# A change to a kernel

A Trainium2 kernel in raw Bass. Each change is traced through the code before it is run; then its result is given, and at the end why.

## The inputs

From the reference program:

~~~python
D_MODEL = 1024
BATCH = 1
SEQ = 256
DEPTH = 2
CHUNK = 64
N_MIXERS = 3
ROPE_THETA = 500000.0
EPS = 1e-6
NEG = -1e30
SWA_HEADS = 16
SWA_KV_HEADS = 2
SWA_HEAD_DIM = 64
SWA_WINDOW = 128
SWA_WINDOW_CHUNKS = SWA_WINDOW // CHUNK
SWA_ROT_DIM = SWA_HEAD_DIM // 4
SWA_QKV_DIM = (SWA_HEADS + 2 * SWA_KV_HEADS) * SWA_HEAD_DIM
SSM_D_INNER = 2 * D_MODEL
SSM_HEAD_DIM = 64
SSM_HEADS = SSM_D_INNER // SSM_HEAD_DIM
SSM_GROUPS = 8
SSM_STATE = 128
SSM_CONV = 4
SSM_BLOCK = CHUNK
SSM_CONV_DIM = SSM_D_INNER + 2 * SSM_GROUPS * SSM_STATE
SSM_IN_DIM = SSM_D_INNER + SSM_CONV_DIM + SSM_HEADS
MLA_HEADS = 16
MLA_Q_RANK = 768
MLA_KV_RANK = 256
MLA_NOPE_DIM = 64
MLA_ROPE_DIM = 32
MLA_V_DIM = 64
MLA_Q_BLOCK = 128
MLA_DOWN_DIM = MLA_Q_RANK + MLA_KV_RANK + MLA_ROPE_DIM
D_FF = 3584
N_EXPERTS = 8
TOP_K = 2
kernel_name = 'hybrid_swa_ssd_mla_moe_trunk'
~~~

The reference program's inputs, by name, type and shape:

~~~text
x: float32 [1, 256, 1024]
positions: int32 [1, 256]
ln_mix: float32 [2, 1024]
ln_ffn: float32 [2, 1024]
ln_final: float32 [1024]
swa_w_qkv: float32 [1, 1024, 1280]
swa_b_qkv: float32 [1, 1280]
swa_sinks: float32 [1, 16]
swa_w_o: float32 [1, 1024, 1024]
ssm_w_in: float32 [1, 1024, 6176]
ssm_conv_w: float32 [1, 4, 4096]
ssm_conv_b: float32 [1, 4096]
ssm_dt_bias: float32 [1, 32]
ssm_a_log: float32 [1, 32]
ssm_d: float32 [1, 32]
ssm_norm: float32 [1, 2048]
ssm_w_out: float32 [1, 2048, 1024]
mla_w_down: float32 [0, 1024, 1056]
mla_q_norm: float32 [0, 768]
mla_kv_norm: float32 [0, 256]
mla_w_uq: float32 [0, 768, 1536]
mla_w_ukv: float32 [0, 256, 2048]
mla_w_o: float32 [0, 1024, 1024]
ffn_w_gu: float32 [1, 1024, 7168]
ffn_w_down: float32 [1, 3584, 1024]
moe_w_router: float32 [1, 1024, 8]
moe_w_gu: float32 [1, 8, 1024, 7168]
moe_w_down: float32 [1, 8, 3584, 1024]
~~~

## The kernel

This version passes the check below. Parts that the changes do not touch are left out, as marked.

~~~python
import math
from contextlib import ExitStack
import numpy as np
import concourse.bass as bass
from concourse import mybir
ALU = mybir.AluOpType
ACT = mybir.ActivationFunctionType
F32 = mybir.dt.float32
F32R = mybir.dt.float32r
I32 = mybir.dt.int32
AXX = mybir.AxisListType.X
P = 128
T = 256
TT = T // P
D = 1024
# ... lines 16 to 18 left out
HEADS, KV, HD = 16, 2, 64
# ... lines 20 to 24 left out
FF = 3584
KF = FF // P
NJ = FF // 512
DI = 2 * D
KI = DI // P
G, REP, N = 8, 4, 128
SH = G * REP
CONV = 4
CT = (DI + 2 * G * N) // P
# ... lines 34 to 39 left out
def build(nc, x, positions, ln_mix, ln_ffn, ln_final, swa_w_qkv, swa_b_qkv, swa_sinks, swa_w_o,
# ... lines 41 to 45 left out
    def sem(name):
        return ctx.enter_context(nc.semaphore(name))
    with ctx:
# ... lines 49 to 72 left out
        FDN0 = FGU0 + 4 * NJ
        Z0 = FDN0 + KF // 2
        GR0, SO0, MOE0 = Z0 + 8, Z0 + 8 + 2 * G, Z0 + 8 + 2 * G + KI // 2
# ... lines 76 to 79 left out
        slot_loaded = [sem(f"slot_loaded{r}") for r in range(RING)]
        hi_ready = sem("hi_ready")
        lo_ready = sem("lo_ready")
        chunk_used = sem("chunk_used")
        def loads_until(n):
            return sum(16 * len(stream[m]) for m in range(n % RING, n + 1, RING))
        slot_base = [loads_until(MOE0 - RING + r) for r in range(RING)]
        def chunk(n, w):
            return tuple(v[:, n % SPLIT, 0:SLOT // w * w].rearrange("p (k n) -> p k n", n=w)
                         for v in (w_hi, w_lo))
        h = sb("h", [P, TT, D])
        xs = sb("xs", [P, TT, D])
        hT = sb("hT", [P, KD, T])
        hT_hi = sb("hT_hi", [P, KD, T], F32R)
        hT_lo = sb("hT_lo", [P, KD, T], F32R)
        ident = sb("ident", [P, P])
        tri = sb("tri", [P, P])
# ... lines 97 to 103 left out
        vT = sb("vT", [P, P])
        cwT = sb("cwT", [P, CONV, CT])
        sinks_in = sb("sinks_in", [P, HEADS])
        sinks = sb("sinks", [P, HEADS])
        dtb = sb("dtb", [P, SH])
        alog = sb("alog", [P, SH])
        dsk = sb("dsk", [P, SH])
        dtw = sb("dtw", [P, KD, SH])
        rw = sb("rw", [P, KD, E])
        pos_i = sb("pos_i", [P, TT], I32)
        st = sb("st", [P, 5, 8])
        trig = sb("trig", [P, 4, TT, 2 * NF])
# ... lines 116 to 121 stand in the diff
        passes_i = sb("passes_i", [P, 1], I32)
        def phase(**shapes):
            with ExitStack() as held:
                return [held.enter_context(nc.sbuf_tensor(name, [P, *s[0]], s[1]))[:] for name, s in shapes.items()]
        qkv, kd, qT, kT, vmid, prob, pT, oT_hi = phase(
            qkv=((TT, QKV), F32), kd=((TT, KV, 2, HD), F32), qT=((PAIRS, T), F32), kT=((KV, T), F32),
            vmid=((KV * HD,), F32), prob=((TT, HEADS, P), F32), pT=((HEADS, P), F32),
            oT_hi=((PAIRS, T), F32R))
        oT_lo, = phase(oT_lo=((PAIRS, T), F32R))
        brow = prob[:].rearrange("p a b c -> p (a b c)")[:, 0:QKV]
        rtmp = pT[:].rearrange("p a b -> p (a b)")[:, 0:4 * (HEADS + KV) * NF]
        vecs = pT[:, 8]
        cwr = pT[:, 9]
# ... lines 135 to 144 stand in the diff
            gselT=((TT, P), F32), yg=((D,), F32), gfin=((D,), F32), cmp8=((2, TT, E * E), F32))
        bank = [ctx.enter_context(nc.psum_tensor(f"bank{i}", [P, 512], F32)) for i in range(8)]
        def place_of(head):
            return (head % 2) * PAIRS + head // 2
        x_loaded, pos_loaded, vec_loaded, bc_loaded, bias_loaded, dtw_loaded = map(
            sem, ("x_loaded", "pos_loaded", "vec_loaded", "bc_loaded", "bias_loaded", "dtw_loaded"))
        const_ready, vec_T, vec_sb = map(sem, ("const_ready", "vec_T", "vec_sb"))
        sq_done, var_done, sqrt_done, xs_done, xT_mm, hT_done, h_done = map(
            sem, ("sq_done", "var_done", "sqrt_done", "xs_done", "xT_mm", "hT_done", "h_done"))
        angle_done, trig_done, qkv_mm, qkv_sb, rope_done, qkT_mm, qkT_sb, s_mm, sm_sub, sm_exp = map(
            sem, ("angle_done", "trig_done", "qkv_mm", "qkv_sb", "rope_done", "qkT_mm", "qkT_sb", "s_mm",
                  "sm_sub", "sm_exp"))
        p_ready, pT_mm, pT_sb, o_mm, o_sb, wo_mm = map(
            sem, ("p_ready", "pT_mm", "pT_sb", "o_mm", "o_sb", "wo_mm"))
        f_gate, f_up, f_silu, f_h, f_T, f_Tsb = map(
            sem, ("f_gate", "f_up", "f_silu", "f_h", "f_T", "f_Tsb"))
        c_dt, c_nabs, c_e, c_u1, c_ln, c_ea, c_dtA, c_acol, c_z, c_zs = map(
            sem, ("c_dt", "c_nabs", "c_e", "c_u1", "c_ln", "c_ea", "c_dtA", "c_acol", "c_z", "c_zs"))
# ... lines 163 to 170 stand in the diff
            m_add = map(sem, ("m_S", "m_gath", "m_xg", "m_gs", "m_gt", "m_gtsb", "m_silu",
                              "m_h", "m_T", "m_Tsb", "m_y", "m_ysb", "m_comb", "m_add"))
# ... lines 173 to 180 stand in the diff
            for a, src in ((0, ln_mix), (16, ln_ffn), (32, ssm_norm), (48, ssm_conv_b)):
                rows = src.rearrange("l (k p) -> (l k) p", p=P)
                sp.dma_start(vecs[a:a + rows.shape[0], :], rows).then_inc(vec_loaded, 16)
            sp.dma_start(cwr, ssm_conv_w[0].rearrange("j (k p) -> (j k) p", p=P)).then_inc(vec_loaded, 16)
            for t in range(TT):
                sp.dma_start(pos_i[:, t:t + 1], positions[0, t * P:(t + 1) * P].unsqueeze(1)
                             ).then_inc(pos_loaded, 16)
            for n, pieces in enumerate(stream):
# ... lines 189 to 198 left out
            with sp.Fori(0, passes, E) as first:
                with sp.Fori(0, E) as e:
                    for c in range(LAYER_CHUNKS):
                        sp.wait_ge(lo_ready, (first + e) * LAYER_CHUNKS + (MOE0 + c - RING + 1))
                        if c < 4 * NJ:
                            src = block_of(moe_w_gu[0, e], (c % 2) * 4, 4, (c // 2 % 2) * FF + (c // 4) * 512, 512)
                        else:
                            src = block_of(moe_w_down[0, e], 2 * (c - 4 * NJ), 2, 0, D)
                        dst = ring[:, c % RING, :].rearrange("p (k n) -> p k n", n=512 if c < 4 * NJ else D)
                        sp.dma_start(dst, src).then_inc(slot_loaded[c % RING], 16)
            for c in range(AHEAD):
                sp.wait_ge(lo_ready, passes * LAYER_CHUNKS + (MOE0 + c - RING + 1))
# ... lines 211 to 213 left out
            sp.dma_start(out[0].rearrange("(t p) d -> p t d", p=P), xs[:]).then_inc(out_stored, 16)
            sp.wait_ge(out_stored, 16)
        @block.gpsimd
        def _(pool_e):
# ... lines 218 to 240 left out
            pool_e.dma_start(dtw[:], block_of(ssm_w_in[0], 0, KD, C0 + G * N, SH)).then_inc(dtw_loaded, 16)
        @block.scalar
        def _(act):
            act.dma_start(h[:], x[0].rearrange("(t p) d -> p t d", p=P)).then_inc(x_loaded, 16)
            def norm(q, ready, at_least):
                act.wait_ge(ready, at_least)
                for t in range(TT):
                    act.activation(xs[:, t, :], h[:, t, :], ACT.Square,
                                   accum_out=st[:, q, t:t + 1]).then_inc(sq_done, 1)
                act.wait_ge(var_done, q + 1)
                act.activation(st[:, q, 4:6], st[:, q, 2:4], ACT.Sqrt).then_inc(sqrt_done, 1)
            split = [0]
            def ahead(n):
                while split[0] <= min(n, MOE0 - 1):
                    m = split[0]
                    act.wait_ge(slot_loaded[m % RING], loads_until(m))
                    if m >= SPLIT:
                        act.wait_ge(chunk_used, m - SPLIT + 1)
                    w = sum(p[3] * p[1] for p in stream[m])
                    act.activation(w_hi[:, m % SPLIT, 0:w], ring[:, m % RING, 0:w], ACT.Copy).then_inc(hi_ready, 1)
                    split[0] += 1
            def norm_hi(q):
                for i in range(4):
                    act.wait_ge(hT_done, 4 * q + i + 1)
                    part = (slice(None), slice((i % 2) * 4, (i % 2) * 4 + 4), slice((i // 2) * P, (i // 2 + 1) * P))
                    act.activation(hT_hi[part], hT[part], ACT.Copy).then_inc(hT_his, 1)
# ... lines 267 to 271 left out
            for n, w in enumerate((512, 512, 256)):
                for t in range(TT):
                    ahead(QKV0 + 2 * n + 3)
                    act.wait_ge(*((qkv_mm, n + 1), (chunk_used, QKV0 + 2 * n + 2))[t])
                    act.activation(qkv[:, t, 512 * n:512 * n + w], bank[3 * t + n][:, 0:w],
                                   ACT.Copy).then_inc(qkv_sb, 1)
            for t in range(TT):
                for i in range(3):
# ... lines 280 to 282 left out
                    act.activation(dst, bank[3 * t + i][:, 0:w * P].rearrange("p (a b) -> p a b", b=P),
                                   ACT.Copy).then_inc(qkT_sb, 1)
            for t in range(TT):
                act.wait_ge(sm_sub, t + 1)
                act.activation(prob[:, t], prob[:, t], ACT.Exp)
                act.activation(sm[:, t, 2], sm[:, t, 2], ACT.Exp).then_inc(sm_exp, 1)
            for t in range(TT):
                if t == 1:
                    act.wait_ge(o_mm, 1)
                for i in range(4):
                    act.wait_ge(pT_mm, 4 * t + i + 1)
                    act.activation(pT[:, 4 * i:4 * i + 4, :], bank[4 * t + i][:].rearrange("p (a b) -> p a b", b=P),
                                   ACT.Copy).then_inc(pT_sb, 1)
                act.wait_ge(o_mm, t + 1)
                for i in range(2):
                    act.activation(oT_hi[:, 4 * i:4 * i + 4, t * P:(t + 1) * P],
                                   bank[2 * t + i][:].rearrange("p (a b) -> p a b", b=P),
                                   ACT.Copy).then_inc(o_sb, 1)
            ahead(WO0 + 5)
            norm(1, h_done, 4)
            ahead(FGU0 + 2)
            norm_hi(1)
            for j in range(NJ + 1):
                for b in range(TT):
                    if j < NJ:
                        ahead(FGU0 + 4 * j + 3)
                        act.wait_ge(*((f_gate, j + 1), (chunk_used, FGU0 + 4 * j + 2))[b])
                        if j >= 1:
                            act.wait_ge(f_h, 2 * (j - 1) + b + 1)
                        act.activation(f_sg[:, b], bank[b][:], ACT.Silu).then_inc(f_silu, 1)
                    else:
                        ahead(FDN0 + 1)
                if j >= 1:
                    for b in range(TT):
                        act.wait_ge(f_T, 2 * (j - 1) + b + 1)
                        act.activation(f_hT_hi[:, 4 * (j - 1):4 * j, b * P:(b + 1) * P],
                                       bank[4 + b][:].rearrange("p (a b) -> p a b", b=P),
                                       ACT.Copy).then_inc(f_This, 1)
            ahead(Z0)
            norm(2, h_done, 8)
            ahead(Z0 + 2)
            norm_hi(2)
            act.wait_ge(bc_loaded, 5 * 16)
            act.activation(dts[:, 5, 0:SH], alog[:], ACT.Exp).then_inc(c_ea, 1)
            act.wait_ge(c_nabs, 1)
            act.activation(dts[:, 2], dts[:, 1], ACT.Exp).then_inc(c_e, 1)
            act.wait_ge(c_u1, 1)
            act.activation(dts[:, 4], dts[:, 3], ACT.Ln).then_inc(c_ln, 1)
            for n in range(4):
                for t in range(TT):
# ... lines 333 to 345 stand in the diff
                                       ACT.Copy).then_inc(c_u, 1)
# ... lines 347 to 368 stand in the diff
                act.activation(xs_hi[:, t], xs[:, t], ACT.Copy).then_inc(xs_his, 1)
            act.dma_start(gfin, ln_final.partition_broadcast(P)).then_inc(gain_loaded, 16)
            act.wait_ge(r_max, 1)
            act.activation(rt[:, 2], rt[:, 1], ACT.Exp).then_inc(r_exp, 1)
            act.wait_ge(r_passes, 1)
            passes = act.value_load(passes_i[0:1, 0:1], min_val=E, max_val=2 * E)
            def gathered(at):
                for k in range(KD):
                    if k % 4 == 0:
                        act.wait_ge(m_gath, at * 2 + (k // 4 + 1))
                    ins = act.activation(xgT_hi[:, k], bank[6 + k // 4][:, (k % 4) * P:(k % 4 + 1) * P], ACT.Copy,
                                         scale=vT[:, 24 + k:25 + k])
                ins.then_inc(m_xghi, 1)
            gathered(0)
            act.sem_inc(m_silu, 1)
            def ahead_e(at, a, b):
                for c in range(a, min(b, LAYER_CHUNKS)):
                    act.wait_ge(slot_loaded[c % RING], at * (LAYER_CHUNKS // RING * 16)
                                + (slot_base[c % RING] + 16 * (c // RING + 1)))
                    act.wait_ge(chunk_used, at * LAYER_CHUNKS + (MOE0 + c - SPLIT + 1))
                    act.activation(w_hi[:, c % SPLIT], ring[:, c % RING], ACT.Copy).then_inc(hi_ready, 1)
            ahead_e(0, 0, AHEAD)
            with act.Fori(0, passes) as it:
                for j in range(NJ):
                    ahead_e(it, max(4 * j, AHEAD), 4 * j + 4)
                    act.wait_ge(chunk_used, it * LAYER_CHUNKS + (MOE0 + 4 * j + 2))
                    act.wait_ge(m_h, it * NJ + (1 + j))
                    act.activation(m_sg[:, 0], bank[0][:], ACT.Silu).then_inc(m_silu, 1)
                    if j >= 1:
                        act.wait_ge(m_T, it * NJ + (1 + j))
                        act.activation(m_hT_hi[:, 4 * (j - 1):4 * j, :],
                                       bank[4 + (j - 1) % 2][:].rearrange("p (a b) -> p a b", b=P),
                                       ACT.Copy).then_inc(m_This, 1)
# ... lines 402 to 405 left out
                act.activation(m_hT_hi[:, KF - 4:KF, :], bank[4 + (NJ - 1) % 2][:].rearrange("p (a b) -> p a b", b=P),
                               ACT.Copy).then_inc(m_This, 1)
                ahead_e(it, 6 * NJ - 1, 6 * NJ)
                ahead_e(it + 1, 0, AHEAD)
                for i in range(2):
                    act.wait_ge(*((m_y, it + 1), (chunk_used, it * LAYER_CHUNKS + (MOE0 + LAYER_CHUNKS)))[i])
                    act.activation(yg[:, 512 * i:512 * (i + 1)], bank[2 + i][:], ACT.Copy).then_inc(m_ysb, 1)
            act.wait_ge(var_done, 5)
            act.activation(st[:, 4, 4:6], st[:, 4, 2:4], ACT.Sqrt).then_inc(sqrt_done, 1)
        @block.tensor
        def _(pe):
            def product(o, stat, mov, start, stop):
                pe.matmul(o, stat[0], mov[0], start=start, stop=False)
                pe.matmul(o, stat[0], mov[1], start=False, stop=False)
                return pe.matmul(o, stat[1], mov[0], start=False, stop=stop)
            def part(pair, *at):
                return tuple(v[(slice(None), *at)] for v in pair)
            def have(n):
                pe.wait_ge(lo_ready, n + 1)
# ... lines 425 to 428 left out
            pe.transpose(bank[0][:, P:2 * P], cwr[:], ident[:]).then_inc(vec_T, 1)
# ... lines 430 to 440 left out
            pe.wait_ge(hT_los, 4)
            for n, w in enumerate((512, 512, 256)):
# ... lines 443 to 445 left out
                for half in range(2):
                    have(QKV0 + 2 * n + half)
                    wv = part(chunk(QKV0 + 2 * n + half, w), slice(0, 4))
                    for t in range(TT):
# ... lines 450 to 453 left out
                        if t == 1 or half == 1:
                            ins.then_inc((qkv_mm, chunk_used)[t], 1)
# ... lines 456 to 498 left out
            def times_1024(n, stat, outs, done):
                for half in range(2):
                    have(n + half)
                    wv = chunk(n + half, 512)
                    for t in range(TT):
                        for k in range(4):
                            ins = product(outs[t], part(stat, 4 * half + k, slice(t * P, (t + 1) * P)),
                                          part(wv, k), half == 0 and k == 0, half == 1 and k == 3)
                        if t == 1 or half == 1:
                            ins.then_inc((done, chunk_used)[t], 1)
            pe.wait_ge(o_los, 4)
# ... lines 510 to 512 left out
            pe.wait_ge(hT_los, 8)
            def f_transposes(j):
                for b in range(TT):
                    pe.wait_ge(f_h, 2 * j + b + 1)
                    if j >= 1:
                        pe.wait_ge(f_Tsb, 2 * (j - 1) + b + 1)
                    for a in range(4):
                        ins = pe.transpose(bank[4 + b][:, a * P:(a + 1) * P], f_hh[:, b, a * P:(a + 1) * P],
                                           ident[:])
                    ins.then_inc(f_T, 1)
            for j in range(NJ):
                for gu, done in ((0, f_gate), (1, f_up)):
                    if j >= 1:
                        pe.wait_ge((f_silu, f_h)[gu], 2 * j)
                    times_1024(FGU0 + 4 * j + 2 * gu, hTs, [bank[2 * gu + b][:] for b in range(TT)], done)
# ... lines 528 to 546 stand in the diff
            for t in range(TT):
                for k in range(KD):
                    ins = pe.matmul(bank[6][:, t * SH:(t + 1) * SH], hT[:, k, t * P:(t + 1) * P], dtw[:, k, :],
                                    start=(k == 0), stop=(k == KD - 1))
            ins.then_inc(c_dt, 1)
            pe.wait_ge(hT_los, 12)
            for n in range(4):
                if n >= 2:
                    pe.wait_ge(c_zs, 2 * n - 2)
                times_1024(Z0 + 2 * n, hTs, [bank[(2 * n + t) % 4][:] for t in range(TT)], c_z)
            pe.wait_ge(c_dtA, 1)
            dtA = dts[:, 8].rearrange("p (t h) -> p t h", t=TT)
            pe.matmul(bank[7][:, 0:SH], tri[:], dtA[:, 0, :], start=True, stop=True)
# ... lines 560 to 565 stand in the diff
                        pe.wait_ge(c_u, 2 * s)
                    for half in range(2):
                        have(GR0 + 2 * s + half)
                        wv = chunk(GR0 + 2 * s + half, 512)
                        for i in range(4):
                            for k in range(4):
                                ins = product(bank[i // 2][:, (i % 2) * T:(i % 2 + 1) * T],
                                              part(wv, k, slice(i * P, (i + 1) * P)), part(hTs, 4 * half + k),
                                              half == 0 and k == 0 and i % 2 == 0,
# ... lines 575 to 580 stand in the diff
                    if g >= 1:
                        pe.wait_ge(c_yadd, g)
                    for r in range(REP):
# ... lines 584 to 598 stand in the diff
                                            dtA[:, t, g * REP + r:g * REP + r + 1].to_broadcast([P, P]), tri[:],
                                            start=True, stop=True)
                    ins.then_inc(c_abc, 1)
                    pe.wait_ge(c_xc, 4 * (g + 1))
                    if g >= 1:
                        pe.wait_ge(c_xd, 2 * g)
                    for t in range(TT):
                        for i in range(2):
                            ins = pe.transpose(bank[2][:, t * T + i * P:t * T + (i + 1) * P],
                                               XC[:, i, t * P:(t + 1) * P], ident[:])
                    ins.then_inc(c_xT, 1)
# ... lines 610 to 628 stand in the diff
            for t in range(TT):
                for k in range(KD):
                    ins = pe.matmul(bank[0][:, t * E:(t + 1) * E], hT[:, k, t * P:(t + 1) * P], rw[:, k, :],
                                    start=(k == 0), stop=(k == KD - 1))
            ins.then_inc(r_logit, 1)
            pe.wait_ge(r_sel, 1)
            chosen = rt[:, 5].rearrange("p (t e) -> p t e", t=TT)
# ... lines 636 to 665 left out
            with pe.Fori(0, passes) as it:
                def have_e(c):
                    pe.wait_ge(lo_ready, it * LAYER_CHUNKS + (MOE0 + c + 1))
# ... lines 669 to 676 left out
                for j in range(NJ):
                    for gu in range(2):
# ... lines 679 to 681 left out
                        for half in range(2):
                            c = 4 * j + 2 * gu + half
                            have_e(c)
                            wv = chunk(c, 512)
# ... lines 686 to 688 left out
                            ins.then_inc(chunk_used, 1)
# ... lines 690 to 693 left out
                for c in range(2 * NJ):
# ... lines 695 to 702 left out
                    wv = chunk(4 * NJ + c, D)
# ... lines 704 to 711 left out
                    ins.then_inc(chunk_used, 1)
            combine(passes)
        @block.vector
        def _(dve):
            def root(q, n, src, var, rooted, v_inc, rooted_at):
                s, v, r, i, u = (src[:, 2 * a:2 * a + 2] for a in (0, 1, 2, 3, 0))
                dve.tensor_scalar(v, s, 1.0 / n, EPS, ALU.mult, ALU.add).then_inc(var, v_inc)
# ... lines 719 to 730 left out
            def norm(q, gain_at):
                dve.wait_ge(sq_done, 2 * q + 2)
                i = root(q, D, st[:, q], var_done, sqrt_done, 1, q + 1)
                for t in range(TT):
                    dve.tensor_scalar(xs[:, t, :], h[:, t, :], i[:, t:t + 1], None, ALU.mult).then_inc(xs_done, 1)
# ... lines 736 to 746 left out
            def norm_lo(q, i):
                dve.wait_ge(hT_his, 4 * q + i + 1)
                part = (slice(None), slice((i % 2) * 4, (i % 2) * 4 + 4), slice((i // 2) * P, (i // 2 + 1) * P))
                dve.tensor_tensor(hT_lo[part], hT[part], hT_hi[part].bitcast(F32), ALU.subtract).then_inc(hT_los, 1)
            split = [0]
            def ahead(n):
                while split[0] <= min(n, MOE0 - 1):
                    m = split[0]
                    dve.wait_ge(hi_ready, m + 1)
                    w = sum(p[3] * p[1] for p in stream[m])
                    dve.tensor_tensor(w_lo[:, m % SPLIT, 0:w], ring[:, m % RING, 0:w],
                                      w_hi[:, m % SPLIT, 0:w].bitcast(F32), ALU.subtract).then_inc(lo_ready, 1)
                    split[0] += 1
            dve.wait_ge(vec_T, 1)
            dve.tensor_copy(vT[:, 0:80], bank[0][:, 0:80])
            dve.tensor_copy(cwT[:].rearrange("p a b -> p (a b)"), bank[0][:, P:2 * P]).then_inc(vec_sb, 1)
# ... lines 763 to 780 left out
            for bits in (5, 13, 21, 60):
                part = float(np.float32(left)) if bits == 60 else math.floor(left * 2.0 ** bits) / 2.0 ** bits
# ... lines 783 to 812 left out
            scale = HD ** -0.5
# ... lines 814 to 844 left out
            for t in range(TT):
                for i in range(2):
                    dve.wait_ge(o_sb, 2 * t + i + 1)
                    part = (slice(None), slice(4 * i, 4 * i + 4), slice(t * P, (t + 1) * P))
                    dve.tensor_tensor(oT_lo[part], bank[2 * t + i][:].rearrange("p (a b) -> p a b", b=P),
                                      oT_hi[part].bitcast(F32), ALU.subtract).then_inc(o_los, 1)
            for n in range(2):
                ahead(WO0 + 2 * n + 3)
                for t in range(TT):
                    dve.wait_ge(*((wo_mm, n + 1), (chunk_used, WO0 + 2 * n + 2))[t])
                    hh = h[:, t, 512 * n:512 * (n + 1)]
                    dve.tensor_tensor(hh, hh, bank[4 + 2 * n + t][:], ALU.add).then_inc(h_done, 1)
            norm(1, 16)
            def f_lo(j):
                for b in range(TT):
                    dve.wait_ge(f_This, 2 * j + b + 1)
                    part = (slice(None), slice(4 * j, 4 * j + 4), slice(b * P, (b + 1) * P))
                    dve.tensor_tensor(f_hT_lo[part], bank[4 + b][:].rearrange("p (a b) -> p a b", b=P),
                                      f_hT_hi[part].bitcast(F32), ALU.subtract).then_inc(f_Tsb, 1)
            for j in range(NJ):
# ... lines 865 to 868 left out
                for b in range(TT):
                    dve.wait_ge(*((f_up, j + 1), (chunk_used, FGU0 + 4 * j + 4))[b])
# ... lines 871 to 876 left out
            dve.wait_ge(chunk_used, FDN0 + KF // 2)
            for t in range(TT):
                for i in range(2):
                    hh = h[:, t, 512 * i:512 * (i + 1)]
                    dve.tensor_tensor(hh, hh, bank[2 * t + i][:], ALU.add).then_inc(h_done, 1)
            norm(2, 8)
            ahead(Z0 + 2)
            dve.memset(U[:, :, 0:3], 0.0).then_inc(c_pad, 1)
            dve.wait_ge(c_dt, 1)
            v2 = [dts[:, i] for i in range(12)]
            by_t = [dts[:, i].rearrange("p (t h) -> p t h", t=TT) for i in range(12)]
            dve.tensor_tensor(by_t[0], bank[6][:, 0:2 * SH].rearrange("p (t h) -> p t h", t=TT),
                              dtb[:].unsqueeze(1).to_broadcast([P, TT, SH]), ALU.add)
# ... lines 890 to 894 left out
            dve.tensor_scalar(v2[3], v2[2], 1.0, None, ALU.add).then_inc(c_u1, 1)
            dve.drain()
            dve.tensor_scalar(v2[6], v2[3], -1.0, None, ALU.add)
# ... lines 898 to 900 left out
            dve.tensor_tensor(v2[6], v2[6], v2[7], ALU.add)
# ... lines 902 to 907 left out
            dve.tensor_tensor(v2[6], v2[6], v2[7], ALU.add)
# ... lines 909 to 911 left out
            dve.scalar_tensor_tensor(v2[9], v2[0], 0.0, v2[6], ALU.max, ALU.add)
            dve.wait_ge(c_ea, 1)
            dve.drain()
            dve.scalar_tensor_tensor(by_t[8], by_t[9], -1.0,
                                     dts[:, 5, 0:SH].unsqueeze(1).to_broadcast([P, TT, SH]), ALU.mult,
# ... lines 917 to 961 stand in the diff
                    if g >= 1:
                        dve.wait_ge(c_y, g)
                    for t in range(TT):
                        xt = bank[2][:, t * T:(t + 1) * T].rearrange("p (r c) -> p r c", r=REP)
# ... lines 966 to 1015 stand in the diff
                dve.tensor_tensor(xs_lo[:, t], xs[:, t], xs_hi[:, t].bitcast(F32), ALU.subtract).then_inc(xs_los, 1)
            r2 = [rt[:, i] for i in range(16)]
            r3 = [rt[:, i].rearrange("p (t e) -> p t e", t=TT) for i in range(16)]
            dve.wait_ge(r_logit, 1)
            dve.tensor_copy(r2[0], bank[0][:, 0:TT * E])
            dve.drain()
            dve.tensor_reduce(rt[:, 7, 0:TT], r3[0], AXX, ALU.max)
            c = [cmp8[:, i].rearrange("p t (e j) -> p t e j", e=E) for i in range(2)]
            lj = r3[0].unsqueeze(2).to_broadcast([P, TT, E, E])
            le = r3[0].unsqueeze(3).to_broadcast([P, TT, E, E])
# ... lines 1026 to 1028 left out
            dve.tensor_tensor(c[1], c[1], jlt[:].unsqueeze(1).to_broadcast([P, TT, E, E]), ALU.mult)
            dve.drain()
            dve.tensor_tensor(c[0], c[0], c[1], ALU.add)
            dve.drain()
            dve.tensor_reduce(r3[3], c[0], AXX, ALU.add)
            dve.drain()
            dve.tensor_scalar(r2[5], r2[3], 1.5, None, ALU.is_lt).then_inc(r_sel, 1)
            dve.tensor_tensor(r3[1], r3[0], rt[:, 7, 0:TT].unsqueeze(2).to_broadcast([P, TT, E]),
                              ALU.subtract).then_inc(r_max, 1)
# ... lines 1038 to 1041 left out
            dve.tensor_reduce(rt[:, 8, 0:TT], r3[4], AXX, ALU.add)
            dve.drain()
            dve.reciprocal(rt[:, 8, 0:TT], rt[:, 8, 0:TT])
# ... lines 1045 to 1048 left out
            for i in range(2):
                dve.tensor_tensor(gate17[:, :, i * E:(i + 1) * E], r3[4],
                                  rt[:, 8, 0:TT].unsqueeze(2).to_broadcast([P, TT, E]), ALU.mult)
# ... lines 1052 to 1060 left out
            dve.tensor_scalar(passes_i[:], rt[:, 9, 1:2], float(E), None, ALU.add).then_inc(r_passes, 1)
# ... lines 1062 to 1072 left out
            def gathered_lo(at):
                dve.wait_ge(m_xghi, at + 1)
# ... lines 1075 to 1080 left out
            def ahead_e(at, a, b):
                for c in range(a, b):
                    dve.wait_ge(hi_ready, at * LAYER_CHUNKS + (MOE0 + c + 1))
                    dve.tensor_tensor(w_lo[:, c % SPLIT], ring[:, c % RING], w_hi[:, c % SPLIT].bitcast(F32),
                                      ALU.subtract).then_inc(lo_ready, 1)
            def add(at):
                for t in range(TT):
                    dve.wait_ge(m_comb, at * 2 + (t + 1))
                    for i in range(2):
                        hh = h[:, t, 512 * i:512 * (i + 1)]
# ... lines 1091 to 1093 left out
            with dve.Fori(0, passes) as it:
                def m_lo(j):
                    dve.wait_ge(m_This, it * NJ + (j + 1))
                    dve.tensor_tensor(m_hT_lo[:, 4 * j:4 * j + 4, :],
                                      bank[4 + j % 2][:].rearrange("p (a b) -> p a b", b=P),
                                      m_hT_hi[:, 4 * j:4 * j + 4, :].bitcast(F32), ALU.subtract).then_inc(m_Tsb, 1)
# ... lines 1100 to 1110 left out
                for j in range(NJ):
# ... lines 1112 to 1117 left out
                    dve.wait_ge(chunk_used, it * LAYER_CHUNKS + (MOE0 + 4 * j + 4))
# ... lines 1119 to 1127 left out
                dve.tensor_copy(gselT[:].rearrange("p a b -> p (a b)"), bank[0][:, 0:T]).then_inc(m_gtsb, 1)
# ... lines 1129 to 1132 left out
            for t in range(TT):
                dve.scalar_tensor_tensor(xs[:, t], h[:, t], 1.0, h[:, t], ALU.mult, ALU.mult,
                                         accum_out=st[:, 4, t:t + 1])
# ... lines 1136 to 1157 left out
~~~

## The check

Each version is built for the chip and then run in the instruction-level simulator with its race detector on. The run must end, and the outputs must be finite and agree with the reference within bounds. A version can fail by a data race, a semaphore race, a deadlock, NaN or inf, wrong values, a read of memory that it has not written, or a refusal by the build. The simulator fills memory that was never written with NaN and refuses most reads of bytes that still belong to an earlier tile.

## Change 1, to the kernel above

~~~diff
--- before.py
+++ after.py
@@ -116,6 +116,7 @@
         sm = sb("sm", [P, TT, 4, HEADS])
         dts = sb("dts", [P, 12, 2 * SH])
         rt = sb("rt", [P, 16, TT * E])
+        acol = dts[:, 10:12].rearrange("p a b -> p (a b)")
         flag = sb("flag", [P, 1])
         place17 = sb("place17", [P, TT, 2 * E + 1])
         gate17 = sb("gate17", [P, TT, 2 * E + 1])
@@ -135,10 +136,10 @@
         f_hT_hi, f_hT_lo = phase(f_hT_hi=((KF, T), F32R), f_hT_lo=((KF, T), F32R))
         f_sg, f_hh = xs[:, 0].rearrange("p (t n) -> p t n", t=TT), xs[:, 1].rearrange("p (t n) -> p t n", t=TT)
         z, y, U, acc, XC, Xdt, arg, M, CBm = phase(
-            z=((TT, DI), F32), y=((TT, DI), F32), U=((4, T + 3), F32), acc=((4, T), F32), XC=((4, T), F32),
+            z=((G, TT, 256), F32), y=((G, TT, 256), F32), U=((4, T + 3), F32), acc=((4, T), F32), XC=((4, T), F32),
             Xdt=((TT, REP * 64), F32), arg=((3, REP, P), F32), M=((3, REP, P), F32), CBm=((3, P), F32))
-        yT_hi, _, yT_lo, yT = phase(yT_hi=((KI, T), F32R), under=((TT, DI), F32), yT_lo=((KI, T), F32R),
-                                    yT=((2, 512), F32))
+        yT_hi, yT_lo = phase(yT_hi=((KI, T), F32R), yT_lo=((KI, T), F32R))
+        sq_sums = rt[:, 10].rearrange("p (t g) -> p t g", t=TT)
         m_sg, m_hh, m_hT_hi, m_hT_lo, xgT_hi, xgT_lo, sel, gsel, gselT, yg, gfin, cmp8 = phase(
             m_sg=((1, 512), F32), m_hh=((1, 512), F32), m_hT_hi=((KF, P), F32R), m_hT_lo=((KF, P), F32R),
             xgT_hi=((KD, P), F32R), xgT_lo=((KD, P), F32R), sel=((TT, P), F32R), gsel=((TT, P), F32),
@@ -163,8 +164,8 @@
         c_proj, c_u, c_pad, c_conv, c_xc, c_xT, c_cb, c_abc, c_xd, c_arg, c_exp, c_m, c_y, c_yadd = map(
             sem, ("c_proj", "c_u", "c_pad", "c_conv", "c_xc", "c_xT", "c_cb", "c_abc", "c_xd", "c_arg",
                   "c_exp", "c_m", "c_y", "c_yadd"))
-        c_gated, c_sq, c_var, c_sqrt, c_yn, c_yT, c_yTsb = map(
-            sem, ("c_gated", "c_sq", "c_var", "c_sqrt", "c_yn", "c_yT", "c_yTsb"))
+        c_gated, c_sq, c_var, c_sqrt, c_yT, c_yTsb = map(
+            sem, ("c_gated", "c_sq", "c_var", "c_sqrt", "c_yT", "c_yTsb"))
         r_logit, r_max, r_exp, r_sel, r_cnt, r_passes = map(
             sem, ("r_logit", "r_max", "r_exp", "r_sel", "r_cnt", "r_passes"))
         m_S, m_gath, m_xg, m_gs, m_gt, m_gtsb, m_silu, m_h, m_T, m_Tsb, m_y, m_ysb, m_comb, \
@@ -173,8 +174,8 @@
         out_ready, out_stored = map(sem, ("out_ready", "out_stored"))
         gain_loaded = sem("gain_loaded")
         xs_his, xs_los = map(sem, ("xs_his", "xs_los"))
-        hT_his, hT_los, o_los, f_This, c_yTg, c_yThi, m_This, m_xghi = map(
-            sem, ("hT_his", "hT_los", "o_los", "f_This", "c_yTg", "c_yThi", "m_This", "m_xghi"))
+        hT_his, hT_los, o_los, f_This, c_yThi, m_This, m_xghi = map(
+            sem, ("hT_his", "hT_los", "o_los", "f_This", "c_yThi", "m_This", "m_xghi"))
         block = ctx.enter_context(nc.Block())
         @block.sync
         def _(sp):
@@ -333,13 +334,20 @@
                     i = 2 * n + t
                     ahead(Z0 + 2 * n + 3)
                     act.wait_ge(*((c_z, n + 1), (chunk_used, Z0 + 2 * n + 2))[t])
-                    act.activation(z[:, t, 512 * n:512 * (n + 1)], bank[i % 4][:], ACT.Silu).then_inc(c_zs, 1)
+                    act.activation(z[:, 2 * n:2 * n + 2, t], bank[i % 4][:].rearrange("p (g c) -> p g c", g=2),
+                                   ACT.Silu).then_inc(c_zs, 1)
             act.wait_ge(c_pad, 1)
-            for s in range(G + 1):
+            for s in range(G + 3):
+                tiles = (2 * s, 2 * s + 1, KI + s, KI + G + s)
                 if s < G:
                     for i in range(2):
                         ahead(GR0 + 2 * s + 3)
                         act.wait_ge(*((c_proj, s + 1), (chunk_used, GR0 + 2 * s + 2))[i])
+                        if s >= 1:
+                            act.wait_ge(c_xc, 4 * s)
+                        for a in (2 * i, 2 * i + 1):
+                            act.activation(acc[:, a], bank[i][:, (a % 2) * T:(a % 2 + 1) * T], ACT.Copy,
+                                           scale=cwT[:, CONV - 1, tiles[a]:tiles[a] + 1])
                         if s >= 1:
                             act.wait_ge(c_conv, s)
                         act.activation(U[:, 2 * i:2 * i + 2, 3:], bank[i][:].rearrange("p (a b) -> p a b", b=T),
@@ -347,22 +355,36 @@
                     act.wait_ge(c_conv, s + 1)
                     if s >= 1:
                         act.wait_ge(c_cb, s)
-                    for i, ct in enumerate((2 * s, 2 * s + 1, KI + s, KI + G + s)):
+                    for i, ct in enumerate(tiles):
                         act.activation(XC[:, i], acc[:, i], ACT.Silu,
                                        bias=vT[:, 48 + ct:49 + ct]).then_inc(c_xc, 1)
-                if s >= 1:
-                    act.wait_ge(c_arg, s)
-                    act.activation(arg[:], arg[:], ACT.Exp).then_inc(c_exp, 1)
-            act.wait_ge(c_gated, 1)
-            for t in range(TT):
-                act.activation(z[:, t], y[:, t], ACT.Square, accum_out=st[:, 4, t:t + 1]).then_inc(c_sq, 1)
+                if s == G:
+                    ahead(SO0 + 2)
+                if s == G + 1:
+                    ahead(SO0 + 4)
+                if s == G + 2:
+                    ahead(SO0 + 6)
+                g = s - 1
+                if 0 <= g < G:
+                    act.wait_ge(c_arg, g + 1)
+                    act.activation(arg[:, 0:2], arg[:, 0:2], ACT.Exp)
+                    for r in range(REP):
+                        act.activation(arg[:, 2, r], bank[5][:, r * P:(r + 1) * P], ACT.Exp,
+                                       bias=acol[:, 2 * SH + g * REP + r:2 * SH + g * REP + r + 1])
+                    act.wait_ge(c_cb, g + 1)
+                    act.activation(CBm[:, 2], bank[3][:, P:2 * P], ACT.Copy).then_inc(c_exp, 1)
+                g = s - 3
+                if g >= 0:
+                    act.wait_ge(c_yT, g + 1)
+                    for t in range(TT):
+                        act.activation(xs[:, t, 0:256], y[:, g, t], ACT.Square,
+                                       accum_out=sq_sums[:, t, g:g + 1]).then_inc(c_sq, 1)
+                    for k in range(2):
+                        act.activation(yT_hi[:, 2 * g + k], bank[7][:, k * T:(k + 1) * T], ACT.Copy,
+                                       scale=vT[:, 32 + 2 * g + k:33 + 2 * g + k]).then_inc(c_yThi, 1)
+            ahead(MOE0 - 1)
             act.wait_ge(c_var, 1)
             act.activation(st[:, 4, 4:6], st[:, 4, 2:4], ACT.Sqrt).then_inc(c_sqrt, 1)
-            for i in range(8):
-                act.wait_ge(c_yTg, i + 1)
-                act.activation(yT_hi[:, 4 * (i % 4):4 * (i % 4) + 4, (i // 4) * P:(i // 4 + 1) * P],
-                               yT[:, i % 2].rearrange("p (a b) -> p a b", b=P), ACT.Copy).then_inc(c_yThi, 1)
-            ahead(MOE0 - 1)
             norm(3, h_done, 12)
             for t in range(TT):
                 act.wait_ge(xs_done, 6 + t + 1)
@@ -528,19 +550,20 @@
                     if gu == 0 and j >= 1:
                         f_transposes(j - 1)
             f_transposes(NJ - 1)
-            def times_rows(n, stat, k_tiles):
-                for c in range(k_tiles // 2):
-                    have(n + c)
-                    wv = chunk(n + c, D)
-                    for k in range(2):
-                        for t in range(TT):
-                            for i in range(2):
-                                ins = product(bank[2 * t + i][:], part(stat, 2 * c + k, slice(t * P, (t + 1) * P)),
-                                              part(wv, k, slice(512 * i, 512 * (i + 1))), c == 0 and k == 0,
-                                              c == k_tiles // 2 - 1 and k == 1)
-                    ins.then_inc(chunk_used, 1)
-            pe.wait_ge(f_Tsb, 2 * NJ)
-            times_rows(FDN0, (f_hT_hi, f_hT_lo), KF)
+            def times_rows(n, stat, c, k_tiles):
+                have(n + c)
+                wv = chunk(n + c, D)
+                for k in range(2):
+                    for t in range(TT):
+                        for i in range(2):
+                            ins = product(bank[2 * t + i][:], part(stat, 2 * c + k, slice(t * P, (t + 1) * P)),
+                                          part(wv, k, slice(512 * i, 512 * (i + 1))), c == 0 and k == 0,
+                                          c == k_tiles // 2 - 1 and k == 1)
+                ins.then_inc(chunk_used, 1)
+            for c in range(KF // 2):
+                if c % 2 == 0:
+                    pe.wait_ge(f_Tsb, 2 * (c // 2 + 1))
+                times_rows(FDN0, (f_hT_hi, f_hT_lo), c, KF)
             norm_T(2)
             pe.wait_ge(hT_done, 12)
             pe.wait_ge(dtw_loaded, 16)
@@ -560,6 +583,18 @@
             pe.matmul(bank[7][:, SH:2 * SH], tri[:], dtA[:, 1, :], start=True, stop=True)
             pe.matmul(bank[7][:, 2 * SH:3 * SH], ones[:], dtA[:, 0, :], start=True, stop=True).then_inc(c_acol, 1)
             pe.wait_ge(c_zs, 8)
+            def y_transposes(g):
+                pe.wait_ge(c_gated, g + 1)
+                if g >= 1:
+                    pe.wait_ge(c_yTsb, 2 * g)
+                for k in range(2):
+                    for t in range(TT):
+                        ins = pe.transpose(bank[7][:, k * T + t * P:k * T + (t + 1) * P],
+                                           y[:, g, t, k * P:(k + 1) * P], ident[:])
+                ins.then_inc(c_yT, 1)
+            def out_product(c):
+                pe.wait_ge(c_yTsb, 2 * c + 2)
+                times_rows(SO0, (yT_hi, yT_lo), c, KI)
             for s in range(G + 2):
                 if s < G:
                     if s >= 1:
@@ -575,6 +610,8 @@
                                               half == 1 and k == 3 and i % 2 == 1)
                             if i == 3 or (i == 1 and half == 1):
                                 ins.then_inc((c_proj, chunk_used)[i // 2], 1)
+                if s >= 3:
+                    y_transposes(s - 3)
                 g = s - 2
                 if g >= 0:
                     pe.wait_ge(c_m, g + 1)
@@ -584,15 +621,15 @@
                         xr = slice(r * 64, (r + 1) * 64)
                         pe.matmul(bank[6][:, r * 64:(r + 1) * 64], M[:, 0, r], Xdt[:, 0, xr],
                                   start=True, stop=True)
-                        pe.matmul(bank[6][:, (REP + r) * 64:(REP + r + 1) * 64], M[:, 1, r], Xdt[:, 0, xr],
+                        pe.matmul(bank[6][:, (REP + r) * 64:(REP + r + 1) * 64], M[:, 2, r], Xdt[:, 0, xr],
                                   start=True, stop=False)
-                        ins = pe.matmul(bank[6][:, (REP + r) * 64:(REP + r + 1) * 64], M[:, 2, r],
+                        ins = pe.matmul(bank[6][:, (REP + r) * 64:(REP + r + 1) * 64], M[:, 1, r],
                                         Xdt[:, 1, xr], start=False, stop=True)
                     ins.then_inc(c_y, 1)
                 g = s - 1
                 if 0 <= g < G:
                     if g >= 1:
-                        pe.wait_ge(c_arg, g)
+                        pe.wait_ge(c_exp, g)
                     for t in range(TT):
                         for r in range(REP):
                             ins = pe.matmul(bank[4 + t][:, r * P:(r + 1) * P],
@@ -610,19 +647,17 @@
                     pe.matmul(bank[3][:, 0:T], XC[:, 2, 0:P], XC[:, 3, :], start=True, stop=True)
                     pe.matmul(bank[3][:, T:T + P], XC[:, 2, P:T], XC[:, 3, P:T], start=True,
                               stop=True).then_inc(c_cb, 1)
-            for t in range(TT):
-                pe.wait_ge(c_yn, t + 1)
-                for k in range(KI):
-                    b = k // 4 % 4
-                    i = 4 * t + k // 4
-                    if k % 4 == 0 and i >= 4:
-                        pe.wait_ge(c_yTsb, i - 3)
-                    ins = pe.transpose(bank[4 + b][:, (k % 4) * P:(k % 4 + 1) * P], y[:, t, k * P:(k + 1) * P],
-                                       ident[:])
-                    if k % 4 == 3:
-                        ins.then_inc(c_yT, 1)
-            pe.wait_ge(c_yTsb, 8)
-            times_rows(SO0, (yT_hi, yT_lo), KI)
+                if s == G:
+                    pe.wait_ge(c_u, 2 * G)
+                    pe.wait_ge(c_xd, 2 * G)
+                    pe.wait_ge(c_exp, G)
+                    out_product(0)
+                    out_product(1)
+            for c in (2, 3, 4):
+                out_product(c)
+            y_transposes(G - 1)
+            for c in (5, 6, 7):
+                out_product(c)
             norm_T(3)
             pe.wait_ge(hT_done, 16)
             pe.wait_ge(bc_loaded, 5 * 16)
@@ -917,45 +952,44 @@
                                      ALU.mult).then_inc(c_dtA, 1)
             ahead(GR0 - 1)
             dve.wait_ge(c_acol, 1)
-            acol = dts[:, 10:12].rearrange("p a b -> p (a b)")
             dve.tensor_copy(acol[:, 0:2 * SH], bank[7][:, 0:2 * SH])
             dve.drain()
-            dve.tensor_tensor(acol[:, 2 * SH:3 * SH], acol[:, 0:SH], bank[7][:, 2 * SH:3 * SH], ALU.subtract)
-            dve.drain()
+            dve.tensor_tensor(acol[:, 2 * SH:3 * SH], bank[7][:, 2 * SH:3 * SH], acol[:, 0:SH], ALU.subtract)
+            dve.drain()
+            dve.wait_ge(c_zs, 8)
             for s in range(G + 3):
                 if s < G:
                     ahead(GR0 + 2 * s + 2)
                     dve.wait_ge(c_u, 2 * s + 2)
-                    if s >= 1:
-                        dve.wait_ge(c_xc, 4 * s)
-                    for tap in range(CONV):
+                    for tap in range(CONV - 1):
                         for i, ct in enumerate((2 * s, 2 * s + 1, KI + s, KI + G + s)):
-                            w = cwT[:, tap, ct:ct + 1]
-                            if tap == 0:
-                                ins = dve.tensor_scalar(acc[:, i], U[:, i, 0:T], w, None, ALU.mult)
-                            else:
-                                ins = dve.scalar_tensor_tensor(acc[:, i], U[:, i, tap:tap + T], w, acc[:, i],
-                                                               ALU.mult, ALU.add)
-                        if tap < CONV - 1:
+                            ins = dve.scalar_tensor_tensor(acc[:, i], U[:, i, tap:tap + T], cwT[:, tap, ct:ct + 1],
+                                                           acc[:, i], ALU.mult, ALU.add)
+                        if tap < CONV - 2:
                             dve.drain()
                     ins.then_inc(c_conv, 1)
                     ahead(GR0 + 2 * s + 3)
+                if s == G + 1:
+                    ahead(SO0 + 4)
+                if s == G + 2:
+                    ahead(SO0 + 6)
                 g = s - 2
                 if 0 <= g < G:
                     dve.wait_ge(c_y, g + 1)
-                    yg_ = y[:, :, g * 256:(g + 1) * 256]
-                    dve.tensor_tensor(yg_, yg_, bank[6][:].rearrange("p (t c) -> p t c", t=TT),
+                    dve.tensor_tensor(y[:, g], y[:, g], bank[6][:].rearrange("p (t c) -> p t c", t=TT),
                                       ALU.add).then_inc(c_yadd, 1)
+                    dve.drain()
+                    dve.tensor_tensor(y[:, g], y[:, g], z[:, g], ALU.mult).then_inc(c_gated, 1)
                 g = s - 1
                 if 0 <= g < G:
                     hs = slice(g * REP, (g + 1) * REP)
                     dve.wait_ge(c_abc, g + 1)
                     if g >= 1:
                         dve.wait_ge(c_m, g)
-                    for b, (tile, off) in enumerate(((0, 0), (1, 2), (1, 1))):
+                    for t in range(TT):
                         for r in range(REP):
-                            ins = dve.tensor_scalar(arg[:, b, r], bank[4 + tile][:, r * P:(r + 1) * P],
-                                                    acol[:, off * SH + g * REP + r:off * SH + g * REP + r + 1], 0.0,
+                            ins = dve.tensor_scalar(arg[:, t, r], bank[4 + t][:, r * P:(r + 1) * P],
+                                                    acol[:, t * SH + g * REP + r:t * SH + g * REP + r + 1], 0.0,
                                                     ALU.subtract, ALU.min)
                     ins.then_inc(c_arg, 1)
                     dve.wait_ge(c_xT, g + 1)
@@ -966,50 +1000,39 @@
                         dve.tensor_tensor(Xdt[:, t].rearrange("p (r c) -> p r c", r=REP), xt,
                                           by_t[9][:, t, hs].unsqueeze(2).to_broadcast([P, REP, 64]), ALU.mult)
                         ins = dve.tensor_tensor(
-                            y[:, t, g * 256:(g + 1) * 256].rearrange("p (r c) -> p r c", r=REP), xt,
+                            y[:, g, t].rearrange("p (r c) -> p r c", r=REP), xt,
                             dsk[:, hs].unsqueeze(2).to_broadcast([P, REP, 64]), ALU.mult)
                     ins.then_inc(c_xd, 1)
                     dve.wait_ge(c_cb, g + 1)
                     cb = bank[3][:, 0:3 * P].rearrange("p (b c) -> p b c", b=3)
-                    dve.tensor_tensor(CBm[:, 0], cb[:, 0], tri[:], ALU.mult)
-                    dve.tensor_copy(CBm[:, 1], cb[:, 1])
-                    dve.tensor_tensor(CBm[:, 2], cb[:, 2], tri[:], ALU.mult).then_inc(c_xd, 1)
+                    for t in range(TT):
+                        ins = dve.tensor_tensor(CBm[:, t], cb[:, 2 * t], tri[:], ALU.mult)
+                    ins.then_inc(c_xd, 1)
                     dve.drain()
                     dve.wait_ge(c_exp, g + 1)
-                    for b in range(3):
-                        ins = dve.tensor_tensor(M[:, b], arg[:, b], CBm[:, b].unsqueeze(1).to_broadcast([P, REP, P]),
-                                                ALU.mult)
-                    ins.then_inc(c_m, 1)
-            dve.wait_ge(c_zs, 8)
-            dve.drain()
-            dve.tensor_tensor(y[:], y[:], z[:], ALU.mult).then_inc(c_gated, 1)
-            dve.wait_ge(c_sq, 2)
+                    dve.tensor_tensor(M[:], arg[:], CBm[:].unsqueeze(2).to_broadcast([P, 3, REP, P]),
+                                      ALU.mult).then_inc(c_m, 1)
+                if s == G:
+                    ahead(SO0 + 2)
+                g = s - 3
+                if g >= 0:
+                    dve.wait_ge(c_sq, 2 * (g + 1))
+                    for k in range(2):
+                        dve.wait_ge(c_yThi, 2 * g + k + 1)
+                        dve.scalar_tensor_tensor(yT_lo[:, 2 * g + k], bank[7][:, k * T:(k + 1) * T],
+                                                 vT[:, 32 + 2 * g + k:33 + 2 * g + k],
+                                                 yT_hi[:, 2 * g + k].bitcast(F32), ALU.mult,
+                                                 ALU.subtract).then_inc(c_yTsb, 1)
+            ahead(MOE0 - 1)
+            dve.tensor_reduce(st[:, 4, 0:2], sq_sums, AXX, ALU.add)
+            dve.drain()
             i = root(4, DI, st[:, 4], c_var, c_sqrt, 1, 1)
-            for t in range(TT):
-                dve.tensor_scalar(y[:, t], y[:, t], i[:, t:t + 1], None, ALU.mult).then_inc(c_yn, 1)
-            def y_lo(i):
-                dve.wait_ge(c_yThi, i + 1)
-                part = (slice(None), slice(4 * (i % 4), 4 * (i % 4) + 4), slice((i // 4) * P, (i // 4 + 1) * P))
-                dve.tensor_tensor(yT_lo[part], yT[:, i % 2].rearrange("p (a b) -> p a b", b=P),
-                                  yT_hi[part].bitcast(F32), ALU.subtract).then_inc(c_yTsb, 1)
-            for i in range(8):
-                b = i % 4
-                dve.wait_ge(c_yT, i + 1)
-                if i >= 2:
-                    dve.wait_ge(c_yTsb, i - 1)
-                dve.tensor_tensor(yT[:, i % 2].rearrange("p (a b) -> p a b", b=P),
-                                  bank[4 + b][:].rearrange("p (a b) -> p a b", b=P),
-                                  vT[:, 32 + 4 * b:36 + 4 * b].unsqueeze(2).to_broadcast([P, 4, P]),
-                                  ALU.mult).then_inc(c_yTg, 1)
-                if i >= 1:
-                    y_lo(i - 1)
-            y_lo(7)
-            ahead(MOE0 - 1)
             dve.wait_ge(chunk_used, SO0 + KI // 2)
             for t in range(TT):
-                for i in range(2):
-                    hh = h[:, t, 512 * i:512 * (i + 1)]
-                    dve.tensor_tensor(hh, hh, bank[2 * t + i][:], ALU.add).then_inc(h_done, 1)
+                for n in range(2):
+                    hh = h[:, t, 512 * n:512 * (n + 1)]
+                    dve.scalar_tensor_tensor(hh, bank[2 * t + n][:], i[:, t:t + 1], hh, ALU.mult,
+                                             ALU.add).then_inc(h_done, 1)
             norm(3, 24)
             for t in range(TT):
                 dve.wait_ge(xs_his, t + 1)
~~~

### Trace

1. Hunks in order.
 - `acol` is hoisted to build scope as `dts[:,10:12]`.
 - `z` and `y` become `[G,TT,256]`. `yT_hi, yT_lo` lose `under` and `yT`. `sq_sums` is a view of `rt[:,10]`.
 - `c_yn` and `c_yTg` are dropped.
 - ACT: z is stored per group, tap 3 goes into `acc`, the cross block's exp reads bank 5, `CBm[:,2]` is copied from bank 3, and Square and `yT_hi` move into the loop (bank 7).
 - PE: `times_rows` runs per chunk, `y_transposes` uses bank 7, `out_product` uses banks 0–3, and the M order is 0, 2, 1.
 - DVE: three taps, gating in the loop, one M product, `yT_lo` from bank 7, and the norm applied after the projection.

2. Does the new overlay destroy live data? z is 8·2·256·4 = 16 KiB at the phase start, with y in the next 16 KiB. `yT_hi` is 16·256·4 = 16 KiB over z, and `yT_lo` lies over y. `yT_hi[:,2g:2g+2]` is 2 KiB at 2g KiB, exactly `z[:,g]`, whose last reader is the gating product that raises `c_gated`. PE waits for `c_gated`, and ACT waits for `c_yT` before it writes. `yT_lo[:,2g+k]` covers `y[:,g]`, read by the transposes and by Square. DVE waits `c_sq, 2*(g+1)` and `c_yThi`, which itself follows `c_yT`. Every reader is ordered first.

3. Convolution. ACT writes `acc[:,a]` from `bank[i]` scaled by `cwT[:,3,ct]`, then U, then `c_u`. DVE waits `c_u, 2s+2` and adds taps 0, 1, 2 with a drain between taps. Token t at tap 3 reads U[t+3], which is the bank column itself, so the algebra holds. Reuse of `acc`: ACT waits `c_xc, 4*s`, which follows `c_conv`. cwT was written at the start and reaches ACT through many later DVE increments. For s=0 no wait is needed.

4. Cross block. Before, the argument was abc − (a0 − total); now `acol[2SH:]` = total − a0 and is the Exp bias. Index 1 is now tile 1's diagonal and 2 the cross block: `cb[:,2*t]` gives columns 0:P and T:T+P, and bank 3 columns P:2P go to `CBm[:,2]`. PE pairs M2 with `Xdt[:,0]` and M1 with `Xdt[:,1]`, as required. The cross exponent is a sum of decays, so losing the clamp at 0 matters at most by rounding. Bank 5 reuse: PE now waits `c_exp, g`, raised after ACT's reads. `arg[:,2]` and `CBm[:,2]` are rewritten only after `c_arg, g+1`, and DVE waits `c_m, g` before that.

5. Do ACT and DVE meet in one PSUM bank? After `c_cb, g+1`, ACT reads bank 3 columns P:2P while DVE reads columns 0:P and T:T+P, and no wait orders these. In bank 7, `c_yThi` for k=0 lets DVE read columns 0:T while ACT reads T:2T. The Trainium skill's PSUM page says that two engines reading one bank and quadrant at once collide on silicon. Both pairs are reads of disjoint bytes, with no write in either pair. This exposure is not closed by any line; whether the check counts a pair of reads as a conflict stays the open risk.

6. PE against those banks. `y_transposes(g)` waits `c_yTsb, 2*g`, after both readers. Bank 7's earlier acol values are read before the loop. `out_product(0)` overwrites banks 0–3: `c_u, 16` covers banks 0 and 1, `c_xd, 16` covers bank 2 and DVE's bank 3, and `c_exp, 8` covers ACT's bank 3. Closed.

7. FDN chunks. c=0 waits only `f_Tsb, 2` and writes banks 0–3. `f_transposes(NJ-1)` already waited for `f_h` 14 on PE, after the last gate and up reads. c=12 waits 14 = 2·NJ, and each pair of chunks covers four k tiles. Start and stop flags fall on c=0 and c=13.

8. Deadlock, middle trip s=4. PE does proj 4 (`c_u` 8), y_transposes(1) (`c_gated` 2 from DVE s=3, `c_yTsb` 2 from DVE s=3), y 2 (`c_m` 3), then abc 3 (`c_exp` 3 from ACT s=3). ACT s=4 waits `c_conv` 5, `c_cb` 4, `c_arg` 4, `c_yT` 2. DVE s=4 waits `c_y` 3, `c_exp` 4, `c_sq` 4. Each is produced in the same or an earlier trip without a cycle.

9. The tail. `SPLIT` is left out; the passing `ahead(FGU0 + 2)` ahead of `norm_hi(1)` would already block for 2, so it is at least 3. Taking 3:
 - s=7: `GR0+17` = SO0+1 is split by ACT and DVE.
 - s=8: ACT `ahead(SO0+2)` needs `chunk_used` SO0, met by proj 7. PE then runs products 0 and 1 on lo_ready SO0+2 and `c_yTsb` 4.
 - s=9: SO0+3 and SO0+4 need SO0+1 and SO0+2, met by those products. PE does y_transposes(6) (`c_gated` 7, `c_yTsb` 12), then y 7.
 - s=10: SO0+5 and SO0+6 need SO0+3 and SO0+4, met by products 2 and 3, whose chunks were split by s=9. y_transposes(7) needs `c_yTsb` 14 from DVE s=9. Products 5, 6, 7 need 12, 14, 16, and SO0+7 needs product 4.
 All are reached.

10. DVE hazards. y is written in trip g+1, drained before M, added in g+2, drained, then gated with z after `c_zs, 8`. `st[:,4,0:2]` is reduced after `c_sq` 16 and drained before `root`. `M[:]` over `[P,3,REP,P]` has three free dims, like the router's compare. WAR on M and Xdt is closed by `c_y`.

11. Final scale. The gain `vT[:,32+2g+k]` is per partition of the transposed tile, and the token factor `i[:, t:t+1]` multiplies the product's rows; it commutes with the projection. Variable `n` replaces `i` in the inner loop, so `i` is not shadowed. `xs[:,t,0:256]` is free scratch, since `hT_done` 12 precedes. `sq_sums` is 16 words = TT·G. SBUF shrinks.

12. The riskiest access is the unordered pair of reads in banks 3 and 7; no shared byte is written there, and the writes into those banks are closed by `c_exp`, `c_xd` and `c_yTsb`. The forecast is a pass, with a bank conflict as the main alternative.

Verdict before the run: it passes the check (chance of passing: 66 in 100).

### Result

The version failed with a data race.

~~~text
PsumBankConflict: PSUM bank conflict (core 0): Activation READ(bank3) and the earlier DVE READ(bank3) both use PSUM bank 3, partitions 0-31, and nothing orders them: the earlier instruction is DVE instruction #273 and engine Activation is only synchronized with DVE instructions through #267.
Prior Instruction I-6349 : DVE TensorTensor out=[dt.float32@CBm_set+128:[[384, 128], [1, 128]]] in=[dt.float32@bank3_set+256:[[512, 128], [1, 128]], dt.float32@tri_set:[[128, 128], [1, 128]]] op=AluOpType.mult  update:S[c_xd]++1
Current Instruction I-1083 : ACT Activation wait:S[c_cb]>=1 out=[dt.float32@CBm_set+256:[[384, 128], [1, 128]]] in=[dt.float32@bank3_set+128:[[512, 128], [1, 128]], 0, 1, 0] func=ActivationFunctionType.Copy  update:S[c_exp]++1
~~~

## Trying a fix

Step 5 found this: in bank 3, DVE #273 (CBm+128, raising c_xd) and ACT's copy to CBm+256 after c_cb>=1 are unordered; ACT knows DVE only through #267. ACT must await c_xd 2(g+1). In bank 7, DVE must await both c_yThi increments before either read.

~~~diff
--- before.py
+++ after.py
@@ -372,5 +372,5 @@
                         act.activation(arg[:, 2, r], bank[5][:, r * P:(r + 1) * P], ACT.Exp,
                                        bias=acol[:, 2 * SH + g * REP + r:2 * SH + g * REP + r + 1])
-                    act.wait_ge(c_cb, g + 1)
+                    act.wait_ge(c_xd, 2 * g + 2)
                     act.activation(CBm[:, 2], bank[3][:, P:2 * P], ACT.Copy).then_inc(c_exp, 1)
                 g = s - 3
@@ -1019,5 +1019,5 @@
                     dve.wait_ge(c_sq, 2 * (g + 1))
                     for k in range(2):
-                        dve.wait_ge(c_yThi, 2 * g + k + 1)
+                        dve.wait_ge(c_yThi, 2 * g + 2)
                         dve.scalar_tensor_tensor(yT_lo[:, 2 * g + k], bank[7][:, k * T:(k + 1) * T],
                                                  vT[:, 32 + 2 * g + k:33 + 2 * g + k],
~~~

The second c_xd increment of a group follows both DVE reads of bank 3 and carries the PE write through c_cb; DVE reaches it before waiting for c_exp, so no cycle arises. ACT raises both c_yThi increments without needing c_yTsb of that group. Existing waits order the next writes into both banks. The remaining risk is a later fault hidden by the first stop, in the tail, the overlays or left-out lines. Chance of passing: 85 in 100.

The patched version passed the check.

The run confirms that nothing else in the kernel fails the check once both edits are in, though the patched version was not run on a chip. It did not test the bank 7 edit alone. The patch cures the fault: each pair of reads now has an order. It gives up the overlap of ACT's bank 3 copy with DVE's `Xdt` and `CBm` work, and of the two engines' reads in bank 7.

## Why change 1 failed

The rule that decides the case is the checker's own: two engines in one bank and quadrant with nothing that orders them conflict, reads against reads included, and disjoint columns do not help; the PSUM page of the Trainium skill says the same of two engines there at once. In the group loop before the change only DVE read bank 3, with `dve.tensor_copy(CBm[:, 1], cb[:, 1])` between its two multiplies, so these reads were all one engine's and the rule for two engines did not apply to them. By that page's measurements, a chip whose two reads overlap raises `PSUM_COLLISION` and the readers mostly get wrong data. Whether they overlap in this kernel was not measured.

The trace in hindsight. Step 5 cited the collision, then left it open: "whether the check counts a pair of reads as a conflict stays the open risk". Step 12 rested the pass on "no shared byte is written there". It was assumed, without checking, that two reads of disjoint bytes might be harmless. The PSUM page says reads against reads and disjoint columns are included, and the printed waits, already read in step 5, settled the rest.

Step 5's second pair, bank 7, is unordered in the failing version too: `dve.wait_ge(c_yThi, 2 * g + k + 1)` at k = 0 releases DVE while ACT may still read k = 1. No run reported it, since the first conflict stopped the run.

The counts rechecked in steps 2, 7, 8 and 9 hold. Step 11's "SBUF shrinks" is true only of the `yT_hi` phase: the `z` phase, which is larger, keeps its size, so the peak does not fall.

To carry over. When a change makes a second engine access a PSUM bank, for example by moving one of several reads from VectorE to ScalarE, check that a semaphore orders the two engines' accesses wherever they share a 32-partition quadrant of that bank, even where the columns are disjoint and nothing is written.
